# A change to a kernel

A Trainium2 kernel in raw Bass. Each change is traced through the code before it is run; then its result is given, and at the end why.

## The inputs

From the reference program:

~~~python
D_MODEL = 1024
BATCH = 1
SEQ = 512
DEPTH = 2
HEAD_DIM = 64
A_HEADS = 8
A_KV_HEADS = 2
B_HEADS = 8
B_KV_HEADS = 2
IDX_HEADS = 8
IDX_DIM = 64
WINDOW = 128
BLOCK = 128
TOPK_MAX = 256
ROPE_THETA = 10000.0
D_FF = ((-(-8 * D_MODEL // 3)) + 255) // 256 * 256
ALPHA = (2.0 * DEPTH) ** 0.25
BETA = (8.0 * DEPTH) ** -0.25
A_Q = A_HEADS * HEAD_DIM
A_KV = A_KV_HEADS * HEAD_DIM
B_Q = B_HEADS * HEAD_DIM
B_KV = B_KV_HEADS * HEAD_DIM
I_Q = IDX_HEADS * IDX_DIM
I_K = IDX_DIM
I_W = IDX_HEADS
_PIECES = [A_Q, A_KV, A_KV, B_Q, B_KV, B_KV, I_Q, I_K]
SPLITS = [int(v) for v in np.cumsum(_PIECES)]
D_IN = SPLITS[-1] + I_W
kernel_name = "hybrid_swa_sink_dsa_deepnorm_adaln"
_drawn_inputs = setup_inputs
def setup_inputs(seed: int = 0) -> dict:
    key = jax.random.key(seed)
    ks = jax.random.split(key, 20)
    f32 = jnp.float32
    nrm = lambda k, shape, s: jax.random.normal(k, shape, f32) * s
    x = nrm(ks[0], (BATCH, SEQ, D_MODEL), 1.0)
    c = nrm(ks[1], (BATCH, D_MODEL), 1.0)
    offset = jax.random.randint(ks[2], (BATCH, 1), 0, 1024, dtype=jnp.int32)
    positions = offset + jnp.arange(SEQ, dtype=jnp.int32)[None, :]
    w_ada = nrm(ks[3], (DEPTH, D_MODEL, 6 * D_MODEL), 0.5 * D_MODEL ** -0.5)
    b_ada = nrm(ks[4], (DEPTH, 6 * D_MODEL), 0.01)
    col_scale = np.ones((D_IN,), np.float32)
    col_scale[SPLITS[1]:SPLITS[2]] = BETA
    col_scale[SPLITS[4]:SPLITS[5]] = BETA
    w_in = nrm(ks[5], (DEPTH, D_MODEL, D_IN), D_MODEL ** -0.5) * jnp.asarray(col_scale)
    attn_sinks = nrm(ks[6], (DEPTH, A_HEADS), 1.0)
    g_a = 1.0 + nrm(ks[7], (DEPTH, A_Q), 0.02)
    g_b = 1.0 + nrm(ks[8], (DEPTH, B_Q), 0.02)
    w_o = nrm(ks[9], (DEPTH, A_Q + B_Q, D_MODEL), BETA * (A_Q + B_Q) ** -0.5)
    ln1_g = 1.0 + nrm(ks[10], (DEPTH, D_MODEL), 0.02)
    ln1_b = nrm(ks[11], (DEPTH, D_MODEL), 0.02)
    w_gate = nrm(ks[12], (DEPTH, D_MODEL, D_FF), D_MODEL ** -0.5)
    w_up = nrm(ks[13], (DEPTH, D_MODEL, D_FF), D_MODEL ** -0.5)
    w_down = nrm(ks[14], (DEPTH, D_FF, D_MODEL), BETA * D_FF ** -0.5)
    ln2_g = 1.0 + nrm(ks[15], (DEPTH, D_MODEL), 0.02)
    ln2_b = nrm(ks[16], (DEPTH, D_MODEL), 0.02)
    return {"x": x, "c": c, "positions": positions, "w_ada": w_ada, "b_ada": b_ada,
            "w_in": w_in, "attn_sinks": attn_sinks, "g_a": g_a, "g_b": g_b, "w_o": w_o,
            "ln1_g": ln1_g, "ln1_b": ln1_b, "w_gate": w_gate, "w_up": w_up, "w_down": w_down,
            "ln2_g": ln2_g, "ln2_b": ln2_b}
def setup_inputs(seed=0):
    import zlib
    import numpy as np
    out = dict(_drawn_inputs(seed))
    spreads = {}
    factors = {'attn_sinks': 4.013, 'g_a': 6.032, 'g_b': 5.72}
    for name, (base, spread) in spreads.items():
        noise = np.random.default_rng([zlib.crc32(name.encode()), seed]).standard_normal(out[name].shape)
        drawn = base * np.exp(spread * noise) if base else spread * noise
        out[name] = __import__('jax').numpy.asarray(drawn.astype(out[name].dtype))
    for name, factor in factors.items():
        out[name] = (out[name] * factor).astype(out[name].dtype)
    return out
~~~

## The kernel

This version passes the check below. Parts that the changes do not touch are left out, as marked.

~~~python
from contextlib import ExitStack
import numpy as np
import concourse.bass as bass
from concourse import mybir
F32 = mybir.dt.float32
F32R = mybir.dt.float32r
I32 = mybir.dt.int32
ALU = mybir.AluOpType
ACT = mybir.ActivationFunctionType
P = 128
D_MODEL, SEQ, DEPTH = 1024, 512, 2
HD = 64
# ... lines 13 to 20 left out
T = SEQ // P
KD = D_MODEL // P
HALF = D_MODEL // 2
FC = D_FF // P
FG = (12, FC - 12)
PW = 1024
CW = (512, 328, 512, 256, 512)
CK = (2, 2, 2, 4, 2)
CP = tuple(KD // k for k in CK)
C0P = tuple(sum(CP[:c]) for c in range(5))
WO_P = sum(CP)
GU_P = (WO_P + 8, WO_P + 8 + 2 * FG[0] + FG[0])
DN_P = (GU_P[0] + 2 * FG[0], GU_P[1] + 2 * FG[1])
NP = DN_P[1] + FG[1]
RING = 4
assert NP % RING == 0 and NP == 92 and D_MODEL == 1024 and SEQ == 512
PHASES = [(C0P[c], CP[c]) for c in range(5)] + [(WO_P, 4), (WO_P + 4, 4)]
for _g in range(2):
    PHASES += [(DN_P[_g], FG[_g] // 2), (DN_P[_g] + FG[_g] // 2, FG[_g] // 2)]
WO0, WO1, DN00, DN01, DN10, DN11 = range(5, 11)
BANKS = {0: 0, 1: 4, 2: 0, 3: 0, WO0: 0, WO1: 4, DN00: 0, DN01: 4, DN10: 4, DN11: 0}
GU_BANK = (4, 0)
# ... lines 43 to 45 left out
SC_AT = (None, 0, 256, 640)
# ... lines 47 to 55 left out
QB_STEPS = (None,) * QB_FRONT + (1,) + tuple(4 + 5 * n // 2 for n in range((T - 1) * CP[4]))
ROPE_AT = tuple(QB_STEPS[CP[4] * t + CP[4] - 1] + 2 for t in range(T))
# ... lines 58 to 61 left out
GATE_AT = 63
GAIN_AT = (39, 44, 49, 54, 58, 60, 62, 64)
AFFINE_AT = (4, 8, 18, 28)
EARLY_ROUNDS = 1
ROUND_TILES = {5 * n // 2: (3, 1) for n in range(TOPK // 8 - EARLY_ROUNDS)}
# ... lines 67 to 73 stand in the diff
def keys_of(unit):
# ... lines 75 to 81 stand in the diff
        def sem(name):
            return ctx.enter_context(nc.semaphore(name))
        bank = [ctx.enter_context(nc.psum_tensor(f"bank{i}", [P, 512], F32)) for i in range(8)]
        w_raw = sb("w_raw", [P, RING, PW])
        w_hi = sb("w_hi", [P, RING, PW], F32R)
        w_lo = sb("w_lo", [P, RING, PW], F32R)
        xs = sb("xs", [P, T, D_MODEL])
        hT_hi = sb("hT_hi", [P, KD, SEQ], F32R)
        hT_lo = sb("hT_lo", [P, KD, SEQ], F32R)
        scratch = sb("scratch", [P, PW])
        ada_w = sb("ada_w", [P, RING, PW])
        ada_acc = sb("ada_acc", [P, 2, PW])
        gt_row = sb("gt_row", [P, D_MODEL])
        g_row = sb("g_row", [P, D_MODEL])
        b_row = sb("b_row", [P, D_MODEL])
        ident = sb("ident", [P, P])
        ones = sb("ones", [P, P])
# ... lines 99 to 101 left out
        cc = sb("cc", [P, 2, KD])
        modb = sb("modb", [P, 6 * DEPTH, KD])
        mod = sb("mod", [P, 6 * DEPTH, KD])
# ... lines 105 to 135 left out
        with ExitStack() as ffn:
            gu_hi = sb("gu_hi", [P, FG[0], SEQ], F32R, on=ffn)
            gu_lo = sb("gu_lo", [P, FG[0], SEQ], F32R, on=ffn)
            silu_g = sb("silu_g", [P, 2, SEQ], on=ffn)
            gu = sb("gu", [P, 2, SEQ], on=ffn)
# ... lines 141 to 154 left out
        piece_used = sem("piece_used")
# ... lines 156 to 160 left out
        h_hi = sem("h_hi")
        h_lo = sem("h_lo")
# ... lines 163 to 166 left out
        roped = sem("roped")
# ... lines 168 to 195 left out
        gate_read = sem("gate_read")
        gu_ready = sem("gu_ready")
        gu_hi_ready = sem("gu_hi_ready")
        gu_lo_ready = sem("gu_lo_ready")
# ... lines 200 to 211 stand in the diff
            return RING + l * NP + p + 1
        def gained(p):
            l, j = p // NP, (p % NP - WO_P) % 4
            return [(slice(kk * 512, (kk + 1) * 512), gcol[:, l, j // 2, (2 * j + kk) % 4:(2 * j + kk) % 4 + 1])
# ... lines 216 to 218 left out
        def place(q, t):
            return WO0_ORDER.index(t) if q == WO0 else t
        def wait_phase(eng, l, q, t):
            if place(q, t) < T - 1:
                eng.wait_ge(tile_done, l * 33 + 3 * q + place(q, t) + 1)
            else:
                eng.wait_ge(piece_used, used(l, PHASES[q][0] + PHASES[q][1] - 1))
# ... lines 226 to 229 left out
        def at_tile(stage, t):
            return T * stage + t + 1
        def at_chunk(l, c, t):
            return 20 * l + 4 * c + t + 1
        def at_roped(l, c, t):
            return (12 * l if c % 2 == 0 else 8 * l) + 4 * (c // 2) + t + 1
# ... lines 236 to 303 left out
        def _(pool):
# ... lines 305 to 330 left out
            def gained_low_half(l, j):
# ... lines 332 to 334 left out
                nc.gpsimd.tensor_tensor(w_lo[:, p % RING, :], w_raw[:, p % RING, :],
                                        w_hi[:, p % RING, :].bitcast(F32), ALU.subtract).then_inc(lo_ready, 1)
            def affine(stage, t):
                pool.wait_ge(row_in, 32 * stage)
                pool.wait_ge(x_transposed, at_tile(stage, t))
# ... lines 340 to 348 left out
            def ln_rows(stage):
                if stage > 1:
                    pool.wait_ge(affine_done, at_tile(stage - 2, T - 1))
                pool.dma_start(g_row[:], ln_row[stage - 1, 0:1, :].to_broadcast([P, D_MODEL])).then_inc(row_in, 16)
                pool.dma_start(b_row[:], ln_row[stage - 1, 1:2, :].to_broadcast([P, D_MODEL])).then_inc(row_in, 16)
            nc.gpsimd.memset(minus_half[:], -0.5).then_inc(pool_step, 1)
            nc.gpsimd.memset(ident[:], 0.0).then_inc(pool_step, 1)
            nc.gpsimd.memset(band[:], 0.0).then_inc(pool_step, 1)
            nc.gpsimd.memset(ones[:], 1.0).then_inc(consts, 1)
# ... lines 358 to 364 left out
            for l in range(DEPTH):
# ... lines 366 to 372 left out
                pool.wait_ge(roped, at_roped(l, 0, T - 1))
                for g in range(KV_HEADS):
                    other = slice((1 - g) * HD, (2 - g) * HD)
# ... lines 376 to 381 left out
                    rope(l, 2, t)
                for i in range(64 + LAG_ROOT):
                    if i in ASIDE_AT and l == 0:
# ... lines 385 to 390 stand in the diff
                        affine(2 * l, AFFINE_AT.index(i))
                    if i in GAIN_AT:
                        gain(l, GAIN_AT.index(i))
                    if i in WO_AT:
                        gained_low_half(l, WO_AT.index(i))
# ... lines 396 to 398 left out
                if l == 0:
                    base = 5 * KD + RING
                    with pool.Fori(0, FG[0] // 2) as i:
                        for j in range(KD):
                            pool.wait_ge(ada_used, i * KD + (base + j - RING + 1))
# ... lines 404 to 411 left out
        def _(pe):
            nc.tensor.sem_inc(piece_used, RING)
# ... lines 414 to 420 left out
            def transpose_x(stage, t, b0):
# ... lines 422 to 424 left out
                else:
                    pe.wait_ge(xhat_ready, at_tile(stage - 1, t))
                if t >= 2:
                    pe.wait_ge(h_scaled_dve, scaled_dve(stage, t - 2))
                    pe.wait_ge(h_scaled_act, at_tile(stage, t - 2))
                for k in range(KD):
# ... lines 431 to 448 stand in the diff
                p0, n = PHASES[q]
                for j in range(j0, j1):
                    wait_piece(l, p0 + j)
                    if wait_rows:
                        wait_rows(j)
                    s = slot(l, p0 + j)
                    for t in range(T):
                        if j == 0:
                            wait_tile(t)
                        rows = slice(t * P, (t + 1) * P)
# ... lines 459 to 464 left out
                        if t == T - 1:
                            m.then_inc(piece_used, 1)
                        elif j == n - 1:
                            m.then_inc(tile_done, 1)
            def finish_tile(l, q, t, a_hi, a_lo, wait_tile):
                p0, n = PHASES[q]
# ... lines 471 to 473 left out
                for j in range(n - 4, n):
                    if t == 0:
                        wait_piece(l, p0 + j)
# ... lines 477 to 482 left out
                    if t == T - 1:
                        m.then_inc(piece_used, 1)
                if t < T - 1:
                    m.then_inc(tile_done, 1)
            def project_first(l):
                p0, n = PHASES[0]
                for pair in range(2):
                    for j in range(n):
                        s = slot(l, p0 + j)
                        if pair == 0:
                            wait_piece(l, p0 + j)
                        for t in (2 * pair, 2 * pair + 1):
                            if j == 0:
                                pe.wait_ge(h_lo, at_tile(2 * l, t))
# ... lines 497 to 518 left out
            def finish_queries(l, t):
                p0, n = PHASES[2]
# ... lines 521 to 668 left out
            def out_first(l, t):
                p0, n = PHASES[WO0]
# ... lines 671 to 676 left out
                for j in range(n):
                    if t == WO0_ORDER[0]:
                        wait_piece(l, p0 + j)
# ... lines 680 to 685 left out
                    if t == WO0_ORDER[-1]:
                        m.then_inc(piece_used, 1)
# ... lines 688 to 711 left out
            def gate_up(l, g):
                s0 = slot(l, GU_P[g])
                b0 = GU_BANK[g]
                def wait_turn(j, i):
                    pe.wait_ge(hi_ready, i * 4 + converted(l, GU_P[g] + j))
                    pe.wait_ge(lo_ready, i * 4 + converted(l, GU_P[g] + j))
                    pe.wait_ge(gate_read if j % 2 == 0 else gu_ready, i * 2 + (gu_before(l, g) + j // 2 + 1))
                def product(j, cols):
                    s = (s0 + j) % RING
                    for k in range(KD):
                        w = slice(k * P, (k + 1) * P)
                        m = split_product(bank[b0 + j][:, cols], w_hi[:, s, w], w_lo[:, s, w],
# ... lines 724 to 732 stand in the diff
                    for half in range(2):
                        pe.wait_ge(h_lo, at_tile(2 * l + 1, 2 * half + 1))
                        for j in range(4):
                            if half == 0:
                                wait_turn(j, 0)
                                pe.wait_ge(z_done, at_z(l, WO1, j))
                            m = product(j, slice(half * 256, (half + 1) * 256))
                            if half == 1:
# ... lines 741 to 756 stand in the diff
                def wait_rows(j):
                    if half == 0:
                        pe.wait_ge(gu_lo_ready, gu_before(l, g) + 2 * j + 2)
                def wait_tile(t):
                    if q == DN00 and t == 0:
# ... lines 762 to 776 stand in the diff
                    pe.wait_ge(gate_read, gu_before(l, g) + FG[g] + 2)
                    spread_gate(l, 1, 4)
                if not last:
                    accumulate(l, q, 2 if q == DN00 else 0, PHASES[q][1], gu_hi, gu_lo, 2, 512, wait_tile, wait_rows)
                    return
                accumulate(l, q, 0, PHASES[q][1] - 4, gu_hi, gu_lo, 2, 512, wait_tile)
                for t in range(T):
                    finish_tile(l, q, t, gu_hi, gu_lo, wait_tile)
                    if l + 1 < DEPTH and t > 0:
# ... lines 786 to 790 left out
            for l in range(DEPTH):
# ... lines 792 to 811 left out
                if l == 0:
                    pe.wait_ge(proj_evac, at_chunk(l, 3, 2))
                    reduce_mod(2, 2)
# ... lines 815 to 818 left out
                def wait_wo1(t):
                    if t == 0:
                        pe.wait_ge(gt_taken, 2 * l + 1)
                        pe.wait_ge(masked, at_head(l, 7, 7))
# ... lines 823 to 837 stand in the diff
                        pe.wait_ge(z_done, at_z(l, WO0, T - 1))
                    else:
# ... lines 840 to 847 stand in the diff
        def _(act):
            conv = [0]
            def convert(l, upto):
                while conv[0] < min(l * NP + upto, DEPTH * NP):
# ... lines 852 to 856 left out
                    act.wait_ge(piece_used, p + 1)
                    nc.scalar.activation(w_hi[:, p % RING, :], w_raw[:, p % RING, :], ACT.Copy).then_inc(hi_ready, 1)
                    conv[0] += 1
            def build_h(stage, t, b0, upto):
                act.wait_ge(coef_ready, stage + 1)
                act.wait_ge(x_transposed, at_tile(stage, t))
                if stage > 0 or t > 0:
                    act.wait_ge(h_lo, at_tile(stage, t) - 1)
# ... lines 865 to 873 stand in the diff
                                             ACT.Identity, scale=hcoef[:, stage, 0, k:k + 1],
                                             bias=hcoef[:, stage, 1, k:k + 1])
                m.then_inc(h_scaled_act, 1)
                convert(stage // 2, upto)
                act.wait_ge(h_scaled_act, at_tile(stage, t))
                act.wait_ge(h_scaled_dve, scaled_dve(stage, t))
                nc.scalar.activation(hT_hi[:, :, t * P:(t + 1) * P],
                                     scratch[:].rearrange("p (k s) -> p k s", k=KD), ACT.Copy).then_inc(h_hi, 1)
# ... lines 882 to 912 left out
            def copy_keys(l, c):
                act.wait_ge(qk_transposed, at_chunk(l, c, T - 1))
                if c == 1:
                    nc.scalar.activation(kiT[:], bank[4][:], ACT.Copy).then_inc(qk_ready, 1)
                for g in range(KV_HEADS):
                    half = slice(g * HD, (g + 1) * HD)
# ... lines 919 to 951 left out
            def split_y(l, u):
                kind, t = UNITS[u]
                act.wait_ge(y_transposed, at_unit(l, u))
                k0 = 0 if kind == "A" else 4
# ... lines 956 to 977 left out
            def feed(l, g):
                p0 = GU_P[g]
                f0 = gu_before(l, g)
                s0 = slot(l, p0)
                with act.Fori(0, FG[g] // 2) as i:
                    for f in range(2):
# ... lines 984 to 986 left out
                        for j in (2 * f + 4, 2 * f + 5):
                            s = (s0 + j) % RING
                            act.wait_ge(raw_in[s], i * 16 + 16 * ((l * NP + p0 + j) // RING + 1))
                            act.wait_ge(piece_used, i * 4 + (l * NP + p0 + j + 1))
                            nc.scalar.activation(w_hi[:, s, :], w_raw[:, s, :], ACT.Copy).then_inc(hi_ready, 1)
                        act.wait_ge(gu_ready, i * 2 + (f0 + f + 1 + 2))
                        nc.scalar.activation(gu_hi[:, bass.ds(i * 2 + f, 1), :], gu[:, f:f + 1, :], ACT.Copy)\
                            .then_inc(gu_hi_ready, 1)
                conv[0] += 4 * (FG[g] // 2)
            act.dma_start(cc[:, 0, :], c_col).then_inc(c_in, 16)
            act.wait_ge(c_in, 16)
            nc.scalar.activation(cc[:, 1, :], cc[:, 0, :], ACT.Silu).then_inc(rope_table, 1)
            for dst, src in ((modb[:], b_ada), (lnc[:], ln_col), (gcol[:], g_col)):
                act.dma_start(dst, src).then_inc(small_in, 16)
            act.dma_start(nsink[:], sinks.to_broadcast([P, DEPTH, HEADS])).then_inc(small_in, 16)
            act.dma_start(angles[:, 0, 0:32], inv_freq.to_broadcast([P, 32])).then_inc(small_in, 16)
            act.dma_start(angles[:, 0, 32:36].bitcast(I32), positions).then_inc(small_in, 16)
            nc.scalar.sem_inc(gate_read, 2)
# ... lines 1005 to 1008 left out
            for l in range(DEPTH):
# ... lines 1010 to 1031 left out
                nc.scalar.activation(exp_first[:], ident[:, 0:1], ACT.Exp)
# ... lines 1033 to 1036 left out
                for t in range(2):
                    build_h(2 * l + 1, t, 0, 0)
                convert(l, GU_P[0] + 3)
# ... lines 1040 to 1045 stand in the diff
                if l + 1 < DEPTH:
                    for t in range(2):
                        build_h(2 * l + 2, t, 4, 0)
# ... lines 1049 to 1052 left out
        def _(dve):
# ... lines 1054 to 1056 left out
            def step(ins):
                steps[0] += 1
                ins.then_inc(dve_step, 1)
                dve.wait_ge(dve_step, steps[0])
            def convert(l, upto):
                while conv[0] < min(l * NP + upto, DEPTH * NP):
# ... lines 1063 to 1067 left out
                    nc.vector.tensor_tensor(w_lo[:, p % RING, :], w_raw[:, p % RING, :],
                                            w_hi[:, p % RING, :].bitcast(F32), ALU.subtract).then_inc(lo_ready, 1)
                    conv[0] += 1
            def ada_group(g, k0=0, k1=KD):
                for k in range(k0, k1):
                    n = g * KD + k
                    if k > 0:
                        dve.wait_ge(ada_used, n)
                    ada_piece(n, k, g)
            def ada_piece(n, k, g):
                if n < 2 * KD:
# ... lines 1079 to 1101 stand in the diff
                                                    in1=lnc[:, stage, 1, :], op0=ALU.add, op1=ALU.mult))
# ... lines 1103 to 1123 stand in the diff
                dve.wait_ge(x_transposed, at_tile(stage, t))
                if stage > 0 or t > 0:
                    dve.wait_ge(h_hi, at_tile(stage, t) - 1)
                    dve.wait_ge(h_lo, at_tile(stage, t) - 1)
                for k in range(dve_chunks(stage, t)):
                    m = nc.vector.tensor_scalar(scratch[:, k * P:(k + 1) * P],
                                                bank[b0 + 2 * (t % 2)][:, k * P:(k + 1) * P],
                                                hcoef[:, stage, 0, k:k + 1], hcoef[:, stage, 1, k:k + 1],
                                                ALU.mult, ALU.add)
                m.then_inc(h_scaled_dve, 1)
            def split_h(stage, t):
                dve.wait_ge(h_hi, at_tile(stage, t))
                cols = slice(t * P, (t + 1) * P)
                nc.vector.tensor_tensor(hT_lo[:, :, cols], scratch[:].rearrange("p (k s) -> p k s", k=KD),
                                        hT_hi[:, :, cols].bitcast(F32), ALU.subtract).then_inc(h_lo, 1)
            def rope(l, c, t):
                dve.wait_ge(proj_evac, at_chunk(l, c, t))
                if at_roped(l, c, t) > 1:
                    dve.wait_ge(roped_dve, at_roped(l, c, t) - 1)
                step(rotate(nc.vector, c, t))
                rotate_sum(nc.vector, c, t).then_inc(roped_dve, 1)
            def add_index_head(l, i, h):
# ... lines 1146 to 1150 left out
                sc = scores[:, SC_AT[t]:SC_AT[t] + w]
                weight = wi[:, t, h:h + 1]
                if h == 0:
                    nc.vector.tensor_scalar(sc, part, weight, None, ALU.mult).then_inc(idx_acc, 1)
# ... lines 1155 to 1162 left out
            def top_max(t):
                sc = scores[:, SC_AT[t]:SC_AT[t] + (t + 1) * P]
                dve.wait_ge(dve_step, top_step[t])
                nc.vector.max(top8[:, t, :], sc).then_inc(dve_step, 1)
                steps[0] += 1
                top_step[t] = steps[0]
            def top_replace(t):
                sc = scores[:, SC_AT[t]:SC_AT[t] + (t + 1) * P]
# ... lines 1171 to 1181 left out
            def top_mask(t):
                sc = scores[:, SC_AT[t]:SC_AT[t] + (t + 1) * P]
# ... lines 1184 to 1237 left out
            def split_y(l, u):
                kind, t = UNITS[u]
                k0 = 0 if kind == "A" else 4
# ... lines 1241 to 1244 left out
            def residual(l, q, t, first):
                half = (q - WO0) % 2
# ... lines 1247 to 1285 left out
            def last_tiles(l, q, b0):
                second = int(q == DN11)
# ... lines 1288 to 1353 left out
            def attention(l):
                for i in range(64 + LAG_SPLIT):
# ... lines 1356 to 1364 left out
                    for t in MASKS_AT.get(i, ()):
                        top_mask(t)
                    if 0 <= i - LAG_T < 64:
# ... lines 1368 to 1375 stand in the diff
                    if i == 64 + LAG_ROOT:
                        take_gate(l, 0, 4)
                        residual(l, WO0, WO0_ORDER[0], True)
                    if i in ASIDE_AT and l == 0:
                        n = ASIDE_FROM + ASIDE_AT.index(i)
                        ada_group(n // KD, n % KD, n % KD + 1)
                conv[0] += 4
            def feed(l, g):
                p0 = GU_P[g]
                f0 = gu_before(l, g)
                s0 = slot(l, p0)
                with_ada = (l, g) == (0, 0)
                def low_half(i, j):
                    s = (s0 + j) % RING
# ... lines 1390 to 1430 stand in the diff
            dve.wait_ge(rope_table, 1)
            ada_group(0)
            ada_group(1)
            dve.wait_ge(small_in, 16 * 6)
            rope_tables()
            step(nc.vector.tensor_scalar(nsink[:], nsink[:], -1.0, None, ALU.mult))
            take_mod(0, 0)
            take_mod(1, 1)
# ... lines 1439 to 1445 left out
            for l in range(DEPTH):
# ... lines 1447 to 1471 left out
                if l == 0:
                    take_mod(2, 2)
                attention(l)
                for t in WO0_ORDER[1:3]:
                    residual(l, WO0, t, True)
# ... lines 1477 to 1485 stand in the diff
                last_tiles(l, WO1, 0)
# ... lines 1487 to 1493 stand in the diff
                take_gate(l, 1, 4)
                for t in range(2, T):
                    affine(2 * l + 1, t)
                    convert(l, DN_P[0] + 4 + t)
                for half in range(2):
                    q = DN00 + half
# ... lines 1500 to 1511 stand in the diff
                    residual(l, DN10, t, False)
                convert(l, NP)
                if l + 1 < DEPTH:
# ... lines 1515 to 1520 left out
def weight_pieces(w_in, w_o, w_gate, w_up, w_down):
# ... lines 1522 to 1532 left out
    for half in range(2):
        cols = slice(half * HALF, (half + 1) * HALF)
        for k in range(KD):
            out[:, WO_P + 4 * half + k // 2, :, (k % 2) * 512:(k % 2 + 1) * 512] = w_o[:, k * P:(k + 1) * P, cols]
    f0 = 0
# ... lines 1538 to 1548 left out
def paired(a, axis):
# ... lines 1550 to 1552 left out
    b = a.reshape(s[:axis] + (KV_HEADS, PAIRS, n) + s[axis + 1:])
    return np.swapaxes(b, axis, axis + 1).reshape(s)
def kernel(x, c, positions, w_ada, b_ada, w_in, attn_sinks, g_a, g_b, w_o,
# ... lines 1556 to 1558 left out
    def columns(a):
        a = np.asarray(a)
        return np.ascontiguousarray(np.moveaxis(a.reshape(a.shape[:-1] + (-1, P)), -1, 0))
    (x, c, positions, w_ada, b_ada, w_in, attn_sinks, g_a, g_b, w_o, ln1_g, ln1_b, w_gate, w_up, w_down,
# ... lines 1563 to 1568 stand in the diff
    arrays = {
        "x": x.reshape(T, P, D_MODEL),
        "c_col": columns(c[0]),
# ... lines 1572 to 1579 stand in the diff
        "g_col": columns(np.stack([paired(g_a, 1), paired(g_b, 1)], 1)),
    }
    nc = bacc.Bacc("TRN2", target_bir_lowering=False, num_devices=1)
# ... lines 1583 to 1587 left out
    out = nc.dram_tensor("trunk_out", (T, P, D_MODEL), F32, kind="ExternalOutput").ap()
    build_trunk(nc, out=out, **aps)
    r = run_bass_kernel_spmd(nc, [ins], core_ids=[0])
    return r.results[0]["trunk_out"].reshape(1, SEQ, D_MODEL)
~~~

## The check

Each version is built for the chip and then run in the instruction-level simulator with its race detector on. The run must end, and the outputs must be finite and agree with the reference within bounds. A version can fail by a data race, a semaphore race, a deadlock, NaN or inf, wrong values, a read of memory that it has not written, or a refusal by the build. The simulator fills memory that was never written with NaN and refuses most reads of bytes that still belong to an earlier tile.

## Change 1, to the kernel above

~~~diff
--- before.py
+++ after.py
@@ -67,7 +67,10 @@
 ROUND_TILES.update({n: (2,) for n in (11, 16, 21, 26)})
 ROUND_TILES.update({37 + 5 * n // 3: (2,) for n in range(TOPK // 8 - EARLY_ROUNDS - 4)})
 MASKS_AT = {36: (1,), 41: (3,), 54: (2,)}
-SH1, SC1, GT1, SH2, SC2, GT2 = range(6)
+SH1, SC1, SH2, SC2, GT1, GT2 = range(6)
+ADA_ORDER = ((0, SH1), (0, SC1), (0, SH2), (0, SC2), (0, GT1), (1, SH1), (1, SC1), (1, SH2), (1, SC2),
+             (0, GT2), (1, GT1), (1, GT2))
+ADA_COLUMNS = 8
 TAKEN = -3.3e38
 CUT = -3.1e38
 NEG = -1.0e38
@@ -75,7 +78,7 @@
     kind, t = unit
     lo = max(t - 1, 0) * P if kind == "A" else 0
     return lo, (t + 1) * P
-def build_trunk(nc, x, c_col, positions, inv_freq, weights, w_ada, b_ada, ln_col, ln_row, sinks, g_col, out):
+def build_trunk(nc, x, c_col, positions, inv_freq, weights, w_ada, b_ada, b_gate, ln_col, ln_row, sinks, g_col, out):
     with ExitStack() as ctx:
         def sb(name, shape, dt=F32, on=ctx):
             return on.enter_context(nc.sbuf_tensor(name, shape, dt))
@@ -200,12 +203,14 @@
         ada_used = sem("ada_used")
         mod_taken = sem("mod_taken")
         mod_reduced = sem("mod_reduced")
-        gt_diag = sem("gt_diag")
+        gate_in = [sem("gate_in0"), sem("gate_in1")]
         gt_spread = sem("gt_spread")
         gt_taken = sem("gt_taken")
         dve_step = sem("dve_step")
         rope_angle = sem("rope_angle")
         rope_table = sem("rope_table")
+        def acc_of(g):
+            return g % 2 if g < 5 else int(g not in (9, 11))
         def converted(l, p):
             return l * NP + p + 1
         def used(l, p):
@@ -385,6 +390,9 @@
                         ada_fetch(ASIDE_FROM + RING + ASIDE_AT.index(i) + 1)
                     if i in ROPE_AT:
                         rope(l, 4, ROPE_AT.index(i))
+                    if i == ROPE_AT[-1]:
+                        pool.wait_ge(roped, at_roped(l, 4, T - 1))
+                        pool.dma_start(scratch[:], b_gate[2 * l].to_broadcast([P, D_MODEL])).then_inc(gate_in[0], 16)
                     if (i - LAG_ROOT) % 8 == 7 and i > LAG_ROOT:
                         rsqrt(l, (i - LAG_ROOT) // 8)
                     if i in AFFINE_AT and l > 0:
@@ -431,18 +439,19 @@
                     m = pe.transpose(bank[b0 + 2 * (t % 2) + k // 4][:, (k % 4) * P:(k % 4 + 1) * P],
                                      xs[:, t, k * P:(k + 1) * P], ident[:])
                 m.then_inc(x_transposed, 1)
-            def reduce_mod(g, b, c0=0):
+            def reduce_mod(g, b):
                 if g == 0:
                     pe.wait_ge(consts, 4)
                 pe.wait_ge(ada_used, (g + 1) * KD)
                 for k in range(KD):
-                    m = pe.matmul(bank[b][:, c0 + k:c0 + k + 1], ada_acc[:, g % 2, k * P:(k + 1) * P], ones[:, 0:1],
+                    m = pe.matmul(bank[b][:, k:k + 1], ada_acc[:, g % 2, k * P:(k + 1) * P], ones[:, 0:1],
                                   start=True, stop=True)
                 m.then_inc(mod_reduced, 1)
             def spread_gate(l, which, b):
-                pe.wait_ge(gt_diag, 2 * l + which + 1)
+                g = ADA_ORDER.index((l, (GT1, GT2)[which]))
+                pe.wait_ge(ada_used, (g + 1) * KD)
                 for half in range(2):
-                    m = pe.matmul(bank[b + half][:], ones[:], scratch[:, half * 512:(half + 1) * 512],
+                    m = pe.matmul(bank[b + half][:], ones[:], ada_acc[:, acc_of(g), half * 512:(half + 1) * 512],
                                   start=True, stop=True)
                 m.then_inc(gt_spread, 1)
             def accumulate(l, q, j0, j1, a_hi, a_lo, nk, width, wait_tile, wait_rows=None):
@@ -724,9 +733,9 @@
                                           hT_hi[:, k, cols], hT_lo[:, k, cols], k == 0, k == KD - 1)
                     return m
                 def reduce_ada(i):
-                    pe.wait_ge(ada_used, i * KD + 6 * KD)
+                    pe.wait_ge(ada_used, i * KD + 5 * KD)
                     for k in range(KD):
-                        m = pe.matmul(bank[0][:, k:k + 1], ada_acc[:, 1, k * P:(k + 1) * P], ones[:, 0:1],
+                        m = pe.matmul(bank[3][:, k:k + 1], ada_acc[:, 1, k * P:(k + 1) * P], ones[:, 0:1],
                                       start=True, stop=True)
                     m.then_inc(mod_reduced, 1)
                 if g == 0:
@@ -741,16 +750,16 @@
                                 m.then_inc(piece_used, 1)
                             elif j == 1:
                                 transpose_x(2 * l + 1, T - 1, 0)
-                    if l == 0:
-                        reduce_ada(0)
                 else:
                     pe.wait_ge(z_done, at_z(l, DN00, T - 1))
-                with pe.Fori(1 - g, FG[g] // 2) as i:
-                    for j in range(4):
-                        wait_turn(j, i)
-                        product(j, slice(0, SEQ)).then_inc(piece_used, 1)
-                    if (l, g) == (0, 0):
-                        reduce_ada(i)
+                with_ada = (l, g) == (0, 0)
+                for i0, i1 in ((1, 5), (5, 6)) if with_ada else ((1 - g, FG[g] // 2),):
+                    with pe.Fori(i0, i1) as i:
+                        for j in range(4):
+                            wait_turn(j, i)
+                            product(j, slice(0, SEQ)).then_inc(piece_used, 1)
+                        if with_ada and i1 == 5:
+                            reduce_ada(i)
             def down(l, g, half):
                 q = DN00 + 2 * g + half
                 last = (g, half) == (1, 1)
@@ -762,15 +771,14 @@
                         pe.wait_ge(h_scaled_dve, scaled_dve(2 * l + 1, T - 1))
                         pe.wait_ge(h_scaled_act, at_tile(2 * l + 1, T - 1))
                         pe.wait_ge(z_done, at_z(l, WO0, T - 1))
-                        pe.wait_ge(mod_taken, 5 + FG[0] // 2)
+                    elif q == DN00 and t == T - 1:
+                        pe.wait_ge(mod_taken, ADA_COLUMNS)
                     elif q in (DN01, DN11) and t == 0:
                         pe.wait_ge(gt_taken, 2 * l + 2)
                         pe.wait_ge(gu_ready, gu_before(l, g) + FG[g] + 2)
                         pe.wait_ge(gate_read, gu_before(l, g) + FG[g] + 2)
                     elif q == DN10:
                         pe.wait_ge(z_done, at_z(l, DN01, t))
-                        if t == T - 1:
-                            pe.wait_ge(mod_taken, 6 * DEPTH)
                 if q == DN00:
                     accumulate(l, q, 0, 2, gu_hi, gu_lo, 2, 512, wait_tile, wait_rows)
                     pe.wait_ge(gu_ready, gu_before(l, g) + FG[g] + 2)
@@ -823,15 +831,14 @@
                         wait_pT(pe, l, 7, 6)
                         wait_pT(pe, l, 7, 7)
                     if l == 0 and t == 3:
-                        pe.wait_ge(mod_taken, 5)
+                        pe.wait_ge(mod_taken, 4)
                 out_first(l, WO0_ORDER[2])
                 pe.wait_ge(masked, at_head(l, 7, 7))
                 wait_pT(pe, l, 7, 6)
                 wait_pT(pe, l, 7, 7)
                 out_first(l, WO0_ORDER[3])
                 if l == 0:
-                    reduce_mod(3, 7, KD)
-                    reduce_mod(4, 7)
+                    reduce_mod(3, 7)
                 for t in range(T):
                     finish_tile(l, WO1, t, hT_hi, hT_lo, wait_wo1)
                     if t == 0:
@@ -840,8 +847,6 @@
                         transpose_x(2 * l + 1, t - 1, 0)
                 for g in range(2):
                     gate_up(l, g)
-                    if (l, g) == (0, 1):
-                        reduce_mod(6 * DEPTH - 1, 7)
                     down(l, g, 0)
                     down(l, g, 1)
         @block.scalar
@@ -865,9 +870,9 @@
                     act.wait_ge(h_hi, at_tile(stage, t) - 1)
                 if t == 0 and stage % 2 == 1:
                     act.wait_ge(yT_lo, at_unit(stage // 2, 7))
-                    act.wait_ge(gt_spread, 2 * (stage // 2) + 1)
+                    act.wait_ge(gt_taken, 2 * (stage // 2) + 1)
                 elif t == 0 and stage > 0:
-                    act.wait_ge(gt_spread, stage)
+                    act.wait_ge(gt_taken, stage)
                 for k in range(dve_chunks(stage, t), KD):
                     m = nc.scalar.activation(scratch[:, k * P:(k + 1) * P],
                                              bank[b0 + 2 * (t % 2) + k // 4][:, (k % 4) * P:(k % 4 + 1) * P],
@@ -1040,6 +1045,9 @@
                 for t in range(2, T):
                     build_h(2 * l + 1, t, 0, GU_P[0] + 4)
                 feed(l, 0)
+                act.wait_ge(h_lo, at_tile(2 * l + 1, T - 1))
+                act.wait_ge(h_hi, at_tile(2 * l + 1, T - 1))
+                act.dma_start(scratch[:], b_gate[2 * l + 1].to_broadcast([P, D_MODEL])).then_inc(gate_in[1], 16)
                 convert(l, GU_P[1] + 4)
                 feed(l, 1)
                 convert(l, NP)
@@ -1079,23 +1087,26 @@
                     dve.wait_ge(ada_first_in[n % RING], 16 * (n // RING + 1))
                 else:
                     dve.wait_ge(ada_in[n % RING], 16 * ((n - 2 * KD) // RING + 1))
+                acc = ada_acc[:, acc_of(g), :]
                 if k == 0:
-                    if g >= 2:
+                    if g == 11:
+                        dve.wait_ge(gt_spread, 2)
+                    elif g >= 2:
                         dve.wait_ge(mod_reduced, g - 1)
-                    nc.vector.tensor_scalar(ada_acc[:, g % 2, :], ada_w[:, n % RING, :], cc[:, 1, 0:1], None,
-                                            ALU.mult).then_inc(ada_used, 1)
+                    nc.vector.tensor_scalar(acc, ada_w[:, n % RING, :], cc[:, 1, 0:1], None, ALU.mult)\
+                        .then_inc(ada_used, 1)
                 else:
-                    nc.vector.scalar_tensor_tensor(out=ada_acc[:, g % 2, :], in0=ada_w[:, n % RING, :],
-                                                   scalar=cc[:, 1, k:k + 1], in1=ada_acc[:, g % 2, :],
-                                                   op0=ALU.mult, op1=ALU.add).then_inc(ada_used, 1)
-            def take_mod(g, b, c0=0):
+                    nc.vector.scalar_tensor_tensor(out=acc, in0=ada_w[:, n % RING, :], scalar=cc[:, 1, k:k + 1],
+                                                   in1=acc, op0=ALU.mult, op1=ALU.add).then_inc(ada_used, 1)
+            def take_mod(g, b):
                 dve.wait_ge(mod_reduced, g + 1)
-                nc.vector.tensor_tensor(mod[:, g, :], bank[b][:, c0:c0 + KD], modb[:, g, :], ALU.add)\
+                nc.vector.tensor_tensor(mod[:, g, :], bank[b][:, 0:KD], modb[:, g, :], ALU.add)\
                     .then_inc(mod_taken, 1)
                 dve.wait_ge(mod_taken, g + 1)
             def h_coefficients(stage):
                 l, second = stage // 2, stage % 2
-                sh, sc = mod[:, 6 * l + 3 * second, :], mod[:, 6 * l + 3 * second + 1, :]
+                sh = mod[:, ADA_ORDER.index((l, (SH1, SH2)[second])), :]
+                sc = mod[:, ADA_ORDER.index((l, (SC1, SC2)[second])), :]
                 nc.vector.scalar_tensor_tensor(out=hcoef[:, stage, 0, :], in0=sc, scalar=1.0,
                                                in1=lnc[:, stage, 0, :], op0=ALU.add, op1=ALU.mult)
                 step(nc.vector.scalar_tensor_tensor(out=hcoef[:, stage, 1, :], in0=sc, scalar=1.0,
@@ -1103,21 +1114,13 @@
                 nc.vector.tensor_tensor(hcoef[:, stage, 1, :], hcoef[:, stage, 1, :], sh, ALU.add)\
                     .then_inc(coef_ready, 1)
                 dve.wait_ge(coef_ready, stage + 1)
-            def gate_diagonal(l, which):
-                g = 6 * l + (GT1, GT2)[which]
-                if which == 0:
-                    dve.wait_ge(roped, at_roped(l, 4, T - 1))
-                else:
-                    dve.wait_ge(h_lo, at_tile(2 * l + 1, T - 1))
-                step(nc.vector.tensor_scalar(mod[:, g, :], mod[:, g, :], 1.0, None, ALU.add))
-                nc.vector.tensor_tensor(scratch[:].rearrange("p (k s) -> p k s", k=KD),
-                                        ident[:].unsqueeze(1).to_broadcast([P, KD, P]),
-                                        mod[:, g, :].unsqueeze(2).to_broadcast([P, KD, P]), ALU.mult)\
-                    .then_inc(gt_diag, 1)
             def take_gate(l, which, b):
+                dve.wait_ge(gate_in[which], 16 * (l + 1))
                 dve.wait_ge(gt_spread, 2 * l + which + 1)
                 for half in range(2):
-                    m = nc.vector.tensor_copy(gt_row[:, half * 512:(half + 1) * 512], bank[b + half][:])
+                    cols = slice(half * HALF, (half + 1) * HALF)
+                    m = nc.vector.scalar_tensor_tensor(out=gt_row[:, cols], in0=bank[b + half][:], scalar=1.0,
+                                                       in1=scratch[:, cols], op0=ALU.add, op1=ALU.add)
                 m.then_inc(gt_taken, 1)
                 dve.wait_ge(gt_taken, 2 * l + which + 1)
             def scale_h(stage, t, b0):
@@ -1368,8 +1371,6 @@
                         u, h = (i - LAG_T) // 8, (i - LAG_T) % 8
                         if on_dve(u, h):
                             copy_p(l, u, h)
-                    if i == GATE_AT:
-                        gate_diagonal(l, 0)
                     for lag, part in ((LAG_NORM, norm_y), (LAG_ROOT, ask_root), (LAG_SPLIT, split_y)):
                         if (i - lag) % 8 == 7 and i > lag:
                             part(l, (i - lag) // 8)
@@ -1390,41 +1391,42 @@
                     dve.wait_ge(hi_ready, i * 4 + converted(l, p0 + j))
                     nc.vector.tensor_tensor(w_lo[:, s, :], w_raw[:, s, :], w_hi[:, s, :].bitcast(F32),
                                             ALU.subtract).then_inc(lo_ready, 1)
-                def ada_pieces(i, k0, k1):
+                def ada_pieces(i, acc, k0, k1):
                     for k in range(k0, k1):
-                        n = 5 * KD + k
+                        n = 4 * KD + k
                         dve.wait_ge(ada_in[n % RING], i * (16 * KD // RING) + 16 * ((n - 2 * KD) // RING + 1))
                         if k == 0:
-                            m = nc.vector.tensor_scalar(ada_acc[:, 1, :], ada_w[:, n % RING, :], cc[:, 1, 0:1],
-                                                        None, ALU.mult)
+                            m = nc.vector.tensor_scalar(acc, ada_w[:, n % RING, :], cc[:, 1, 0:1], None, ALU.mult)
                         else:
                             dve.wait_ge(ada_used, i * KD + n)
-                            m = nc.vector.scalar_tensor_tensor(
-                                out=ada_acc[:, 1, :], in0=ada_w[:, n % RING, :], scalar=cc[:, 1, k:k + 1],
-                                in1=ada_acc[:, 1, :], op0=ALU.mult, op1=ALU.add)
+                            m = nc.vector.scalar_tensor_tensor(out=acc, in0=ada_w[:, n % RING, :],
+                                                               scalar=cc[:, 1, k:k + 1], in1=acc,
+                                                               op0=ALU.mult, op1=ALU.add)
                         m.then_inc(ada_used, 1)
-                with dve.Fori(0, FG[g] // 2) as i:
-                    for f in range(2):
-                        if with_ada:
-                            ada_pieces(i, 4 * f, 4 * f + 4)
-                        low_half(i, 2 * f + 4)
-                        dve.wait_ge(piece_used, i * 4 + used(l, p0 + 2 * f + 1))
-                        dve.wait_ge(gate_read, i * 2 + (f0 + f + 1 + 2))
-                        nc.vector.tensor_tensor(gu[:, f, :], bank[GU_BANK[g] + 2 * f + 1][:], silu_g[:, f, :],
-                                                ALU.mult).then_inc(gu_ready, 1)
-                        low_half(i, 2 * f + 5)
-                        dve.wait_ge(gu_hi_ready, i * 2 + (f0 + f + 1))
-                        at = bass.ds(i * 2 + f, 1)
-                        nc.vector.tensor_tensor(gu_lo[:, at, :], gu[:, f:f + 1, :],
-                                                gu_hi[:, at, :].bitcast(F32), ALU.subtract).then_inc(gu_lo_ready, 1)
-                        dve.wait_ge(gu_lo_ready, i * 2 + (f0 + f + 1))
-                    if with_ada:
-                        dve.wait_ge(mod_reduced, i + 6)
-                        nc.vector.tensor_tensor(mod[:, bass.ds(i + 5, 1), :],
-                                                bank[0][:, 0:KD].unsqueeze(1),
-                                                modb[:, bass.ds(i + 5, 1), :], ALU.add).then_inc(mod_taken, 1)
+                for i0, i1 in ((0, 1), (1, 5), (5, 6)) if with_ada else ((0, FG[g] // 2),):
+                    with dve.Fori(i0, i1) as i:
+                        for f in range(2):
+                            if with_ada and i0 > 0:
+                                ada_pieces(i, ada_acc[:, acc_of(4 + i0), :], 4 * f, 4 * f + 4)
+                            low_half(i, 2 * f + 4)
+                            dve.wait_ge(piece_used, i * 4 + used(l, p0 + 2 * f + 1))
+                            dve.wait_ge(gate_read, i * 2 + (f0 + f + 1 + 2))
+                            nc.vector.tensor_tensor(gu[:, f, :], bank[GU_BANK[g] + 2 * f + 1][:], silu_g[:, f, :],
+                                                    ALU.mult).then_inc(gu_ready, 1)
+                            low_half(i, 2 * f + 5)
+                            dve.wait_ge(gu_hi_ready, i * 2 + (f0 + f + 1))
+                            at = bass.ds(i * 2 + f, 1)
+                            nc.vector.tensor_tensor(gu_lo[:, at, :], gu[:, f:f + 1, :],
+                                                    gu_hi[:, at, :].bitcast(F32), ALU.subtract)\
+                                .then_inc(gu_lo_ready, 1)
+                            dve.wait_ge(gu_lo_ready, i * 2 + (f0 + f + 1))
+                        if with_ada and i1 == 5:
+                            dve.wait_ge(mod_reduced, i + 4)
+                            nc.vector.tensor_tensor(mod[:, bass.ds(i + 4, 1), :],
+                                                    bank[3][:, 0:KD].unsqueeze(1),
+                                                    modb[:, bass.ds(i + 4, 1), :], ALU.add).then_inc(mod_taken, 1)
                 if with_ada:
-                    dve.wait_ge(mod_taken, 5 + FG[0] // 2)
+                    dve.wait_ge(mod_taken, ADA_COLUMNS)
                 conv[0] += 4 * (FG[g] // 2)
             nc.vector.sem_inc(gu_ready, 2)
             dve.wait_ge(consts, 4)
@@ -1477,9 +1479,7 @@
                 convert(l, WO_P + 8)
                 residual(l, WO0, WO0_ORDER[3], True)
                 if l == 0:
-                    dve.wait_ge(mod_reduced, 5)
-                    take_mod(3, 7, KD)
-                    take_mod(4, 7)
+                    take_mod(3, 7)
                     h_coefficients(1)
                 else:
                     h_coefficients(3)
@@ -1487,7 +1487,6 @@
                 feed(l, 0)
                 if l == 0:
                     h_coefficients(2)
-                gate_diagonal(l, 1)
                 affine(2 * l + 1, 0)
                 affine(2 * l + 1, 1)
                 convert(l, DN_P[0] + 5)
@@ -1500,12 +1499,10 @@
                     convert(l, PHASES[q][0] + PHASES[q][1] + (3, 2)[half])
                     for t in range(T):
                         residual(l, q, t, True)
-                    if (l, half) == (0, 0):
-                        ada_group(6 * DEPTH - 1)
+                    if l == 0:
+                        ada_group(10 + half)
                 convert(l, GU_P[1] + 4)
                 feed(l, 1)
-                if l == 0:
-                    take_mod(6 * DEPTH - 1, 7)
                 convert(l, DN_P[1] + 5)
                 for t in range(T):
                     convert(l, DN_P[1] + 5 + t)
@@ -1563,6 +1560,8 @@
      ln2_g, ln2_b) = map(np.asarray, (x, c, positions, w_ada, b_ada, w_in, attn_sinks, g_a, g_b, w_o, ln1_g,
                                       ln1_b, w_gate, w_up, w_down, ln2_g, ln2_b))
     one, zero = np.ones((D_MODEL,), np.float32), np.zeros((D_MODEL,), np.float32)
+    b_vectors = b_ada.reshape(DEPTH, 6, D_MODEL)
+    order = [6 * l + (0, 1, 3, 4, 2, 5)[v] for l, v in ADA_ORDER]
     rows = np.stack([np.stack([g, b]) for l in range(DEPTH)
                      for g, b in ((ln1_g[l], ln1_b[l]), (ln2_g[l], ln2_b[l]))])
     before = np.concatenate([np.stack([one, zero])[None], rows[:-1]])
@@ -1572,8 +1571,9 @@
         "positions": positions.reshape(T, P).T,
         "inv_freq": (ROPE_THETA ** (-np.arange(HD // 2) / (HD // 2))).astype(np.float32)[None],
         "weights": weight_pieces(w_in, w_o, w_gate, w_up, w_down),
-        "w_ada": w_ada.reshape(DEPTH, KD, P, 6, PW).transpose(0, 3, 1, 2, 4).reshape(6 * DEPTH, KD, P, PW),
-        "b_ada": columns(b_ada.reshape(6 * DEPTH, D_MODEL)),
+        "w_ada": w_ada.reshape(DEPTH, KD, P, 6, PW).transpose(0, 3, 1, 2, 4).reshape(6 * DEPTH, KD, P, PW)[order],
+        "b_ada": columns(b_vectors.reshape(6 * DEPTH, D_MODEL)[order]),
+        "b_gate": b_vectors[:, (2, 5)].reshape(2 * DEPTH, 1, D_MODEL),
         "ln_col": columns(before),
         "ln_row": rows,
         "sinks": paired(attn_sinks, 1)[None],
~~~

### Trace

1. Diff hunks in order.
 - Constants: SH1..GT2 renumbered; `ADA_ORDER` and `ADA_COLUMNS = 8` are new.
 - Signature: `b_gate` added.
 - Semaphores: `gt_diag` becomes `gate_in[0..1]`; `acc_of(g)` picks a half of `ada_acc`.
 - Pool: at `ROPE_AT[-1]`, a DMA of `b_gate[2*l]` into `scratch`.
 - PE: `reduce_mod` loses `c0`. `spread_gate` multiplies `ones` by `ada_acc` after a wait on `ada_used`. `reduce_ada` moves to bank 3 and runs for i = 1..4 only. `reduce_mod(4, 7)` and `reduce_mod(11, 7)` go. `down` waits change to `ADA_COLUMNS`.
 - ACT: `build_h` waits on `gt_taken`; a DMA of `b_gate[2*l+1]` goes into `scratch`.
 - DVE: `ada_piece` waits, `take_mod`, `h_coefficients`, `take_gate`, the split `feed` loop; `gate_diagonal` goes; `ada_group(10 + half)` is added in the DN00/DN01 loop for l = 0.
 - Host: `w_ada` and `b_ada` reordered, `b_gate` added.

2. Host order. `(0, 1, 3, 4, 2, 5)[v]` maps SH1, SC1, SH2, SC2, GT1, GT2 to the original columns 0, 1, 3, 4, 2, 5. `b_vectors[:, (2, 5)]` is [2, 2, 1024], reshaped to [4, 1, 1024]; row 2l is GT1 and row 2l+1 is GT2. The indexing closes. The declaration loop for the arrays is left out.

3. Does `mod` hold what `h_coefficients` reads? Stage 0 reads columns 0 and 1, stage 1 reads 2 and 3, stage 2 reads 5 and 6, stage 3 reads 7 and 8. `take_mod` writes 0..3. The feed loop writes `mod[:, bass.ds(i + 4, 1), :]` for i = 1..4, which is 5..8. That makes 8 increments of `mod_taken`, equal to `ADA_COLUMNS`. This closes.

4. Which accumulator half does each group use? Groups 0..4 use 0, 1, 0, 1, 0; groups 5..8 use 1; 9 uses 0; 10 uses 1; 11 uses 0. In `feed`, `acc_of(4 + i0)` gives acc_of(5) = 1 for i0 = 1 and acc_of(9) = 0 for i0 = 5. For i = 1, n is 32 + k and the index adds i*8, so pieces 40..47 are group 5. For i = 5 they are 72..79, group 9. The DVE's numbering agrees with the order.

5. Bank 3 in `reduce_ada`: is it still in use by the transposes? `transpose_x(1, 3, 0)` uses banks 2 and 3. PE's peeled first trip waits `pe.wait_ge(h_lo, at_tile(2 * l + 1, 2 * half + 1))`, which for half = 1 is tile 3. The low half follows h_hi, which ACT issues after waiting on both scaled counts for tile 3. So bank 3 has been read before `reduce_ada(1)`. At the other end, DN00 writes bank 3 at t = T-1 only after `mod_taken` reaches 8. Both sides close.

6. Gate rows. `spread_gate(0, 0)` has g = 4 and waits `ada_used` 40; the aside steps supply the fifth group. `spread_gate(0, 1)` has g = 9 and waits for 80, reached at the end of DVE's feed(0, 0). Multiplying by all-ones sums over partitions and replicates the row, and `take_gate` adds 1.0 and the bias. Its inputs are one PSUM tensor and one SBUF tensor, within the Trainium skill's PSUM page rule of at most one VectorE tensor input from PSUM.

7. `scratch` as a DMA target. ACT's DMA waits for h_lo and h_hi of stage 2l+1, tile 3, so the readers of the last h tile are done. `take_gate` waits for `gate_in`, and `build_h` of the next stage waits for `gt_taken`. The pool's DMA waits for the last rope of chunk 4. Whether an omitted attention helper touches `scratch` between step 33 and the gate cannot be seen; no printed line does.

8. Pool's piece fetches are unchanged: `base` = 44, with waits from 41 up to 5*8 + 41 + 7 = 88. Feed now ends at `ada_used` 80, so this loop stays open until group 10 is consumed. Pieces 80..83 need at most a wait of 80 (i = 4, j = 7), so the start of group 10 is fetched. Whether work after this loop is needed sooner lies in left-out lines.

9. The waits of `ada_piece`. The new code is `if g == 11: dve.wait_ge(gt_spread, 2)` and `elif g >= 2: dve.wait_ge(mod_reduced, g - 1)`. Group 2 waits 1, group 3 waits 2, group 4 waits 3. `reduce_mod(2, 2)` brings the count to 3 before attention, so those are met. The feed groups do not pass through this function. Groups 10 and 11 do, by `ada_group(10 + half)`.

10. What does group 10 need? With g = 10 and k = 0 the wait is `mod_reduced` >= 9. The increments are:
 - `reduce_mod` for groups 0, 1, 2, 3: counts 1..4. `take_mod(3, 7)` waits for exactly 4.
 - `reduce_ada(i)` under `if with_ada and i1 == 5`, with i in 1..4: counts 5..8. DVE's `dve.wait_ge(mod_reduced, i + 4)` gives 5, 6, 7, 8, matching one for one.
 - `reduce_ada(0)`, `reduce_mod(4, 7)` and `reduce_mod(6 * DEPTH - 1, 7)` are all deleted. `spread_gate` increments `gt_spread` only.
 The final value is 8.

11. Could a left-out line supply a ninth? The calls for groups 0 and 1 are left out, but the passing code pairs `take_mod` and feed waits with groups one to one: 5 after group 4, `i + 6` in feed, 12 for group 11. Its total was 12, and its own `ada_group(11)` waited for 10 after 11 reductions. A hidden extra would have let those waits pass early. The new code's `i + 4` also assumes no extra. So 9 is unreachable.

12. Consequence. After the four DN00 residuals of layer 0, DVE enters `ada_group(10)` and stops at `mod_reduced` 9 with the value at 8. DVE's DN01 residuals and feed(0, 1) lie behind that wait. PE's gate_up(0, 1) needs new `gu_ready` and `lo_ready` counts from DVE's feed, so PE stops too. Pool's fetch loop also waits for `ada_used` 81 and up. No other engine raises `mod_reduced`.

13. Group 11 would have been safe: its half 0 was last read by `spread_gate(0, 1)`, and `gt_spread` 2 covers that. The fault is group 10 alone, where the count by group number no longer equals the count of reductions, because group 4 and group 9 are spread and not reduced.

14. Weighing: the scratch DMA is a possible concern at most, and no printed line makes it a race. The wait for 9 against a total of 8 holds on every schedule. The forecast is a hang in layer 0, just after the first down-projection residuals.

Verdict before the run: it deadlocks (chance of passing: 3 in 100).

### Result

The version deadlocked.

~~~text
DeadlockException: Deadlock detected!
simulate(): machine quiescent with 41 timeline(s) still parked — deadlock:
  core 0 I-10799: parked on SemWait { wait: SyncWait { sync_type: semaphore, id: 124, ant_name: Some("lo_ready"), wait_mode: sem_ge_reg, wait_value: None, wait_reg: Some("SP_tmp_93") }, receive_overhead_ns: 0 }
  core 0 I-10801: parked on SemWait { wait: SyncWait { sync_type: semaphore, id: 170, ant_name: Some("ada_used"), wait_mode: sem_ge_reg, wait_value: None, wait_reg: Some("Pool_tmp_383") }, receive_overhead_ns: 8 }
  core 0 I-3087: parked on SemWait { wait: SyncWait { sync_type: semaphore, id: 124, ant_name: Some("lo_ready"), wait_mode: sem_ge_imm, wait_value: Some(60), wait_reg: None }, receive_overhead_ns: 29 }
~~~

## Trying a fix

Step 10 found it: `ada_group(10)` needs `mod_reduced` 9 and only 8 arrive. Printed, the cut list shows followers: Pool on `ada_used`, and `lo_ready` 60, piece 59 of DN01, while DVE's conversions end at 59. The wait can name group 8's reduction, the last reader of half 1.

~~~diff
--- before.py
+++ after.py
@@ -1093,5 +1093,5 @@
                         dve.wait_ge(gt_spread, 2)
                     elif g >= 2:
-                        dve.wait_ge(mod_reduced, g - 1)
+                        dve.wait_ge(mod_reduced, min(g - 1, ADA_COLUMNS))
                     nc.vector.tensor_scalar(acc, ada_w[:, n % RING, :], cc[:, 1, 0:1], None, ALU.mult)\
                         .then_inc(ada_used, 1)
~~~

Groups 2 to 4 keep their waits. Group 10 waits for 8, which `reduce_ada(4)` supplies after reading half 1, so its first write is ordered behind that read. Group 11 keeps `gt_spread` 2. The remaining risk is what the hang hid: Pool now leaves its fetch loop only after group 10 releases its pieces, the left-out fetches of the last pieces follow, and the layer 1 `scratch` loads have not run. The counts printed close, so a pass is likely. Chance of passing: 82 in 100.

The patched version passed the check.

The run confirms that a wait for 8 ends the hang and that layer 1 with its new `scratch` loads is clean in the simulator; the patched version was not run on a chip. The patch cures the fault and adds no order beyond the last reader of half 1. It gives up no part of the change, and no other printed wait needs mending. The forecast's fetches of the last pieces rest on left-out lines.

## Why change 1 failed

The rule comes from the code: a wait above the sum of all increments never ends. Before the change every group was reduced once and in order, so `mod_reduced` at g - 1 meant that groups 0 to g - 2 had been read. For groups 2 to 4 that included group g - 2, the last user of the same half of `ada_acc`. Group 11 then followed group 10 on half 1, and it was the feed's own wait for 11 that covered that read. A chip would hang too (not run); the Trainium skill's page on debugging hangs lists unsatisfiable semaphore waits as a usual cause.

The trace in hindsight. The forecast was right. Steps 9 to 11 decided it. Step 12 is false in where PE stops: "PE's gate_up(0, 1) needs new `gu_ready` and `lo_ready` counts from DVE's feed, so PE stops too". PE stops earlier, in DN01, since the low half of piece 59 is made only in DVE's next `convert`, behind the parked wait. Steps 2, 7, 8 and 11 touched left-out lines; the deadlock supports step 11's inference that no hidden increment exists, though the printed part of the parked list does not include the DVE's own wait on `mod_reduced`. The patched version's pass, with only this wait changed, also settles the doubts of steps 7 and 8 for the simulator. Step 13's reading of group 11 stands.

To carry over. When some groups stop incrementing a semaphore whose waits are computed from the group number, recount the increments up to each later wait, and check that the new threshold still covers the last reader of the buffer being reused.
